# A change to a kernel

A Trainium2 kernel in raw Bass. Each change is traced through the code before it is run; then its result is given, and at the end why.

## The inputs

From the reference program:

~~~python
D_MODEL = 1024
BATCH = 1
SEQ = 256
DEPTH = 2
EPS = 1e-6
D_FF = 2816
CONV_WIDTH = 4
D_RG = D_MODEL // 2
RG_BLOCKS = 8
RG_C = 8.0
ML_HEADS = 4
D_ML = D_MODEL // 2
ML_HEAD_DIM = D_ML // ML_HEADS
ML_CHUNK = 128
D_AB_IN = 2 * D_RG + 4 * D_ML + 2 * ML_HEADS
NSA_HEADS = 16
NSA_GROUPS = 4
NSA_HEAD_DIM = 64
NSA_KV = NSA_GROUPS * NSA_HEAD_DIM
NSA_WIDTH = NSA_HEADS * NSA_HEAD_DIM
CMP_BLOCK = 32
CMP_STRIDE = 16
CMP_HIDDEN = 256
SEL_BLOCK = 64
SEL_TOPN = 8
WINDOW = 256
NSA_QBLOCK = 64
NSA_BRANCHES = 3
D_NSA_IN = NSA_WIDTH + 6 * NSA_KV + NSA_BRANCHES * NSA_HEADS
FORCED_SCORE = 1e6
N_EVEN = (DEPTH + 1) // 2
N_ODD = DEPTH // 2
PLE_DIM = 256
Q_BLOCK = 128
MLA_HEADS = 8
MLA_Q_LORA = 384
MLA_KV_LORA = 256
MLA_NOPE = 64
MLA_ROPE = 32
MLA_V = 64
MLA_QK = MLA_NOPE + MLA_ROPE
ROPE_THETA = 10000.0
GDN_HEADS = 4
GDN_DK = 128
GDN_DV = 128
GDN_CONV = 4
GDN_CHUNK = 64
GDN_KW = GDN_HEADS * GDN_DK
GDN_VW = GDN_HEADS * GDN_DV
GDN_CONV_CH = 2 * GDN_KW + GDN_VW
def setup_inputs(seed=0):
    out = dict(first_inputs(seed))
    for name, value in second_inputs(seed + 1).items():
        if name != "x":
            out[name + "_2"] = value
    return out
def setup_inputs(seed=0):
    import zlib
    import numpy as np
    out = dict(_drawn_inputs(seed))
    spreads = {}
    factors = {'rg_b_r': 8.0,
     'rg_b_i': 8.0,
     'ml_conv_b': 3.748,
     'ml_b_i': 200.0,
     'nsa_pe_k': 5.193,
     'nsa_k_b1': 8.0,
     'nsa_v_b1': 5.232,
     'nsa_b_gate': 2.873,
     'ln_ffn1_2': 3.174,
     'mla_q_a_norm_2': 8.0,
     'mla_kv_a_norm_2': 6.59,
     'mla_q_norm_2': 8.0,
     'mla_k_norm_2': 8.0,
     'gdn_out_norm_2': 10.957,
     'dsa_q_norm_2': 99.048,
     'dsa_k_norm_2': 31.201,
     'dsa_kidx_norm_2': 49.915,
     'ln_ffn2_2': 3.887,
     'ln_ple_2': 161.804}
    for name, (base, spread) in spreads.items():
        noise = np.random.default_rng([zlib.crc32(name.encode()), seed]).standard_normal(out[name].shape)
        drawn = base * np.exp(spread * noise) if base else spread * noise
        out[name] = jnp.asarray(drawn.astype(out[name].dtype))
    for name, factor in factors.items():
        out[name] = (out[name] * factor).astype(out[name].dtype)
    return out
~~~

## The kernel

This version passes the check below. Parts that the changes do not touch are left out, as marked.

~~~python
import numpy as np
import concourse.bass as bass
from concourse import mybir
from collections import namedtuple
from contextlib import ExitStack
F32 = mybir.dt.float32
I32 = mybir.dt.int32
R32 = mybir.dt.float32r
ALU = mybir.AluOpType
ACT = mybir.ActivationFunctionType
# ... lines 11 to 17 stand in the diff
BIG = -1e30
EPS = 1e-6
ROOT = 64.0 / 9
# ... lines 21 to 23 left out
def plan():
# ... lines 25 to 29 left out
    p += two("ab_x") + plain("ab_if", 64) + two("ab_q", "ab_k", "ab_v", "ab_g", "ab_o") + cross("ab_w")
    p += ffn("f2.0") + ffn("f1.1")
    both = lambda r: plain(f"nsa_kw1.{r}", 1024) + plain(f"nsa_vw1.{r}", 1024)
# ... lines 33 to 54 left out
    at, out = 0, {}
# ... lines 56 to 61 left out
        self.at, self.sem, self.names = {}, {}, []
# ... lines 63 to 70 left out
    def wait_ge(self, *names):
        for name in names if self.e is not None else ():
            sem, val = self.b.at[name]
            if self.met.get(sem, 0) < val:
                self.met[sem] = val
                self.e.wait_ge(self.b.sem[sem], val)
# ... lines 77 to 81 left out
    def done(self, inst, inc, sem=None, by=1):
# ... lines 83 to 90 left out
class Vec(Lane):
    pool = False
    def tt(self, out, a, b, op, inc=None, back=1):
        self.hold(back)
        self.done(self.e and self.e.tensor_tensor(out, a, b, op), inc)
    def ts(self, out, a, s1, s2, op0, op1, inc=None, back=1):
# ... lines 97 to 101 left out
    def stt(self, out, a, s, b, op0, op1, inc=None, back=1):
        self.hold(back)
        self.done(self.e and self.e.scalar_tensor_tensor(out, a, s, b, op0, op1), inc)
    def cp(self, out, a, inc=None, back=1):
        self.hold(back)
        self.done(self.e and self.e.tensor_copy(out, a), inc)
    def rec(self, out, a, inc=None, back=1):
        self.hold(back)
        self.done(self.e and self.e.reciprocal(out, a), inc)
    def red(self, out, a, op, inc=None, back=1, negate=False):
        self.hold(back)
        self.done(self.e and self.e.tensor_reduce(out, a, AX.X, op, negate=negate), inc)
    def scan(self, out, a, b, init, op0, op1, inc=None, back=1):
        self.hold(back)
        self.done(self.e and self.e.tensor_tensor_scan(out, a, b, init, op0, op1), inc)
    def sumsq(self, junk, a, acc, inc=None, back=1):
# ... lines 118 to 120 left out
    def least(self, out, a, b, scale, acc, inc=None, back=1):
# ... lines 122 to 124 left out
    def set(self, out, v, inc=None, back=1):
        self.hold(back)
        self.done(self.e and self.e.memset(out, v), inc)
    def max8(self, out, a, inc=None, back=1):
        self.hold(back)
        self.done(self.e and self.e.max(out, a), inc)
    def strike(self, out, m, a, v, inc=None, back=1):
# ... lines 132 to 135 left out
    def rsqrt1(self, y, x, t, inc=None):
        self.tt(t, y, y, MUL)
        self.stt(t, t, 0.5, x, MUL, MUL)
        self.stt(y, t, 1.5, y, SUB, MUL, inc=inc)
    def rsqrt2(self, y, x, t, inc=None):
# ... lines 141 to 143 left out
        self.stt(y, t, 5.0, y, ADD, MUL, inc=inc)
    def rsqrt(self, y, x, t, inc=None):
# ... lines 146 to 148 left out
    def dma(self, dst, src, sem, inc=None):
        self.done(self.e and self.e.dma_start(dst, src), inc, sem, 16)
class Scal(Lane):
    def act(self, out, a, f, inc=None, back=1, **kw):
        self.hold(back)
        self.done(self.e and self.e.activation(out, a, f, **kw), inc)
    def dma(self, dst, src, sem, inc=None):
        self.done(self.e and self.e.dma_start(dst, src), inc, sem, 16)
class Mats(Lane):
    def mm(self, out, l, r, start, stop, inc=None):
        inst = self.e and self.e.matmul(out, l, r, start=start, stop=stop)
        if inc is not None:
            self.done(inst, inc)
    def tr(self, out, a, ident, inc=None):
        inst = self.e and self.e.transpose(out, a, ident)
        if inc is not None:
            self.done(inst, inc)
    def mm3(self, out, lh, ll, rh, rl, start, stop, inc=None):
        self.mm(out, lh, rh, start, False)
        self.mm(out, lh, rl, False, False)
        self.mm(out, ll, rh, False, stop, inc)
# ... lines 170 to 174 left out
        self.q, self.ends, self.before = list(range(len(self.aps))), [()] * len(self.aps), {}
    def take(self, use):
        k = self.q.pop(0)
        assert self.where.setdefault(use, k) == k, use
        self.before[use] = self.ends[k]
        return use
    def free(self, use):
        return self.before[use]
    def give(self, use, *ends):
        k = self.where[use]
        self.q.append(k)
        self.ends[k] = ends
# ... lines 187 to 189 left out
def build(nc, wts, vecs, rows4, rowb, cons, rgw, xin, out):
    ctx = ExitStack()
    with ctx:
        sb = lambda n, s, dt=F32: ctx.enter_context(nc.sbuf_tensor(n, s, dt))
# ... lines 194 to 200 left out
        HHt, HLt = sb("HHt", [128, 768], R32), sb("HLt", [128, 768], R32)
# ... lines 202 to 206 left out
        ps = Banks([ctx.enter_context(nc.psum_tensor(f"ps{i}", [128, 512], F32))[:, :] for i in range(8)])
        book = Book()
        def v3(ap, a):
            return ap.rearrange("p (a b) -> p a b", a=a)
# ... lines 211 to 214 left out
        def each(ap, n, m):
            return ap.unsqueeze(2).to_broadcast([ap.shape[0], n, m])
        X = v3(Xt[:, :], 2)
        XB = v3(XBt[:, :], 8)
        XH, XL = XB[:, :, 0:256], XB[:, :, 256:512]
# ... lines 220 to 223 left out
        hs = lambda h: slice(h * 128, h * 128 + 128)
        IDN, ONES, CAUS = con("ident"), con("ones"), con("caus")
# ... lines 226 to 231 left out
        def sm(n):
            a = fill["small"]
            fill["small"] = a + n
            assert a + n <= 1024, a + n
            return small[:, a:a + n]
# ... lines 237 to 261 left out
        def raw(name):
            if name in ("ab_if", "ev_ab"):
                return work[:, 19072:19136]
            a = AT[name] % NSLOT * SLOT + (1024 if name[:7] == "nsa_vw1" else 0)
            return ring[:, a:a + COLS[name]]
        def wide(name):
            o = POS[name] % 2 * SLOT
            return WH[:, o:o + COLS[name]], WL[:, o:o + COLS[name]]
# ... lines 270 to 291 left out
        def flipped(t, kt):
            return f"{t}.xl{kt // 2}" if kt % 2 else f"{t}.xl{kt // 2}.0"
        def on_pool(name, part):
            return part == 1 and COLS[name] == 2048 and name not in BUSY
        def hi(A, name, which=None):
# ... lines 297 to 306 left out
        def lo(E, name, which=None):
            for part in (parts(name) if which is None else which) if name else ():
                if part in parts(name) and f"{name}:lo{part}" not in E.mine and on_pool(name, part) == E.pool:
                    wh, wl, w = cut(name, part)
                    E.wait_ge(f"{name}:hi{part}")
                    E.tt(wl, w, wh.bitcast(F32), SUB, inc=f"{name}:lo{part}")
# ... lines 313 to 316 left out
        def cm_pe(P, piece, t, head=None, between=None):
# ... lines 318 to 320 left out
            for kts in (range(2), range(2, 4), range(4, 8)) if head else (range(8),):
                for u in range(2):
                    P.wait_ge(f"{piece}:lo{u}")
                    for kt in kts:
                        P.wait_ge(flipped(t, kt))
# ... lines 326 to 333 left out
        def tms_pe(P, pieces, nk, n, t, between=None, head=None, halves=False):
            last = pieces[-1]
            for i in range(2):
                ps.take(f"{last}/{i}")
            if halves:
                ps.take(f"{last}/b")
            for c, piece in enumerate(pieces):
                wh, wl = wide(piece)
                for js in (range(2), range(2, nk)) if head and c == 0 else (range(nk),):
                    for i in range(2):
                        P.wait_ge(*ps.free(f"{last}/{i}"))
                        if halves and i:
                            P.wait_ge(f"{piece}:lo0", f"{piece}:lo1", *ps.free(f"{last}/b"))
                            for e in range(2):
                                for j in js:
                                    kt, ws = c * nk + j, slice(j * n + e * 256, j * n + e * 256 + 256)
                                    P.mm3(ps[f"{last}/{'b' if e else i}"][:, 0:256], XH[:, kt, hs(i)], XL[:, kt, hs(i)], wh[:, ws], wl[:, ws],
                                          kt == 0, kt == 7, inc=(piece if e else f"{piece}:b") if j == nk - 1 else f"{piece}:a" if e and j == 1 else None)
                            continue
                        for j in js:
                            kt = c * nk + j
                            for part in range((j * n + n - 1) // 1024 + 1):
                                P.wait_ge(f"{piece}:lo{part}")
                            P.wait_ge(flipped(t, kt))
                            key = (piece if i else f"{piece}:i0") if j == nk - 1 else f"{piece}:a" if i and nk == 4 and j == 1 else None
                            P.mm3(ps[f"{last}/{i}"][:, 0:n], XH[:, kt, hs(i)], XL[:, kt, hs(i)], wh[:, j * n:j * n + n],
                                  wl[:, j * n:j * n + n], kt == 0, kt == 7, inc=key)
                        if between:
                            between(P, c, i)
                    if head and c == 0 and js[0] == 0:
                        head.pe(P, 1)
            for i in range(2):
                ps.give(f"{last}/{i}", f"{last}.e{i}")
            if halves:
                ps.give(f"{last}/b", f"{last}.e1")
# ... lines 369 to 379 left out
        def in_dve(V, t, q, src, back=1):
# ... lines 381 to 408 left out
        def last_dve(V, t):
            lo(V, ahead(f"{t}_w0.1"), (0,))
            for n in range(2):
                for i in range(2):
                    xv = X[:, i, n * 512:n * 512 + 512]
                    V.wait_ge(f"{t}_w{n}.1" + ("" if i else ":i0"))
# ... lines 415 to 439 left out
        def embed_pe(P, li, n, i, use, key):
            ps.take(use)
            P.wait_ge(f"pl_p_{li}:lo", *ps.free(use))
            for kt in range(2):
                P.wait_ge(f"pl_i_{li}:lo{kt}")
                ws = slice(n * 512, n * 512 + 512)
                P.mm3(ps[use], PH[:, kt, hs(i)], PLO[:, kt, hs(i)], embed_wide(WH, kt)[:, ws], embed_wide(WL, kt)[:, ws], kt == 0, kt == 1,
                      inc=key if kt else None)
        n_ss, n_x, n_r, n_h, n_t, n_q, n_s4, n_s5, n_f = sm(2), sm(2), sm(2), sm(2), sm(2), sm(2), sm(4), sm(4), sm(2)
        DG, RB = work[:, NW - 512:NW - 256], work[:, NW - 256:NW]
        follow = {}
        def flip_pe(P, t, src, half, key):
            for q in (2 * half, 2 * half + 1):
                ps.take(f"{t}.tr{q}")
            for i in range(2):
                P.wait_ge(key(i, half))
                for q in (2 * half, 2 * half + 1):
                    P.wait_ge(*ps.free(f"{t}.tr{q}"))
                    for u in range(2):
                        kt = 2 * q + u
                        P.tr(ps[f"{t}.tr{q}"][:, u * 256 + i * 128:u * 256 + i * 128 + 128], src[:, i, hs(kt)], IDN,
                             inc=f"{t}.tr{q}" if u and i else None)
            for q in (2 * half, 2 * half + 1):
                ps.give(f"{t}.tr{q}", f"{t}.xl{q}")
        def flip_act(A, t, g, half, amid=None):
            for q in (2 * half, 2 * half + 1):
                if amid and q % 2:
                    amid(A)
                A.wait_ge(f"{t}.tr{q}")
                for u in range(2):
                    kt = 2 * q + u
                    A.act(XH[:, kt, :], ps[f"{t}.tr{q}"][:, u * 256:u * 256 + 256], ACT.Copy, scale=g[:, kt:kt + 1],
                          inc=f"{t}.xh{q}" if u else None, back=2 if kt else 1)
        def flip_dve(V, t, g, q):
            V.wait_ge(f"{t}.xh{q}")
            for u in range(2):
                kt = 2 * q + u
                V.stt(XL[:, kt, :], ps[f"{t}.tr{q}"][:, u * 256:u * 256 + 256], g[:, kt:kt + 1], XH[:, kt, :].bitcast(F32),
                      MUL, SUB, inc=flipped(t, kt), back=2 if u else 1)
        def flip_pool(G, t):
            for q in range(4):
                sl = slice(2 * q, 2 * q + 2)
                G.wait_ge(f"{t}.xl{q}")
                G.tt(XF[:, sl, :], XH[:, sl, :].bitcast(F32), XL[:, sl, :].bitcast(F32), ADD, inc=f"{t}.xf" if q == 3 else None,
                     back=2 if q else 1)
        def unscaled(t, g, prev, rows, whole=False):
# ... lines 486 to 488 left out
            def act(A, early=None, amid=None, late=None, between=None):
                def square(half, i):
                    A.wait_ge(f"{prev}.x{i}{half}")
                    A.act(SQ4[:, half, i, :], X[:, i, half * 512:half * 512 + 512], ACT.Square,
                          accum_out=n_s4[:, 2 * half + i:2 * half + i + 1], inc=(f"{t}.sq" if half else f"{t}.sqa") if i else None)
                flip_act(A, t, g, 0, amid)
                if early:
# ... lines 496 to 511 stand in the diff
                if q in (4, 5):
                    V.wait_ge(f"{t}.sq")
                    V.tt(n_ss, n_s4[:, 0:2], n_s4[:, 2:4], ADD)
                    V.ts(n_x, n_ss, ROOT / 1024, ROOT * EPS, MUL, ADD)
                    V.rsqrt0(n_r, n_x)
                if q in (4, 6):
                    V.rsqrt1(n_r, n_x, n_t)
                    V.rsqrt2(n_r, n_x, n_t, inc=f"{t}.nr")
                    for i in range(2) if rows else ():
                        V.ts(DG[:, hs(i)], IDN, n_r[:, i:i + 1], None, MUL, None, inc=f"{t}.dg" if i else None, back=1 + i)
            follow[prev] = Stage(pe, act, dve, (lambda G: flip_pool(G, t)) if whole else None)
            return follow[prev]
        def unscaled2(t, g, prev):
# ... lines 525 to 527 left out
            def act(A):
                norm.act(A)
                for n in range(2):
                    for i in range(2):
                        A.wait_ge(f"{t}.gx{i}{n}")
                        A.act(SQ4[:, n, i, :], quarter(GX, n, i), ACT.Square, accum_out=n_s5[:, 2 * n + i:2 * n + i + 1],
                              inc=f"{t}.sq2" if n and i else None)
# ... lines 535 to 540 left out
            def dve(V, q):
# ... lines 542 to 545 left out
                if q == 4:
# ... lines 547 to 554 left out
                    V.rsqrt(n_r, n_ss, n_t, inc=f"{t}.nr")
                    for i in range(2):
                        V.ts(DG[:, hs(i)], IDN, n_r[:, i:i + 1], None, MUL, None, inc=f"{t}.dg" if i else None, back=1 + i)
# ... lines 558 to 561 left out
        def row_pe(P, t, use=None):
            bank = use or ps.take(f"{t}.rb")
            P.wait_ge(f"{t}.dg", *ps.free(bank))
            P.mm(ps[bank][:, 0:256], ONES, DG, True, True, inc=f"{t}.rb")
            if use is None:
                ps.give(bank, f"{t}.rbe")
        def row_dve(V, t, use=None):
            V.wait_ge(f"{t}.rb")
            V.cp(RB, ps[use or f"{t}.rb"][:, 0:256], inc=f"{t}.rbe")
        def softplus_dve(V, t, step, dst, x, t1, t2, t3, inc=None):
# ... lines 572 to 593 left out
        hbr, hbi, c4, gqk, nea, dnb, dib = sm(4), sm(4), sm(4), sm(1), sm(1), sm(8), sm(8)
# ... lines 595 to 629 left out
        def ffn(t, g, prev):
# ... lines 631 to 634 left out
            first = t == "f1.0"
# ... lines 636 to 666 left out
            def product(P, j, u, kts):
                piece, use = f"{t}.{j}", f"{t}.{'gu'[u]}{j}"
                wh, wl = wide(piece)
                for kt in kts:
                    P.wait_ge(flipped(t, kt))
# ... lines 672 to 693 left out
            def opening_pe(P, kts, keys):
# ... lines 695 to 702 left out
                for kt in kts:
                    P.wait_ge(flipped(t, kt))
# ... lines 705 to 710 left out
            def joint_pe(P):
# ... lines 712 to 723 left out
                for kt in range(2):
                    P.wait_ge(flipped(t, kt))
# ... lines 726 to 781 left out
            def act(A):
                if first:
                    norm.act(A, early=lambda A: start_act(A, "b"), amid=lambda A: start_act(A, "a"), late=lambda A: start_act(A, "c"),
                             between=lambda A, part: hi(A, f"{t}.1", (part,)))
                else:
                    hi(A, f"{t}.0", (0, 1))
                    norm.act(A)
                hi(A, f"{t}.1", (1,) if after else (0, 1))
                for j in range(NFF):
                    nx2, b = ahead(f"{t}.{j}"), j % 2
                    if j >= NARROW:
                        A.wait_ge(f"{t}.{j}:g")
                        A.act(LW[:, b, 0:256], ps[f"{t}.g{j}"][:, 256:512], ACT.Copy, inc=f"{t}.gl{j}")
                    hi(A, nx2, (0,) if j else (0, 1))
                    A.wait_ge(f"{t}.gm{j}")
                    A.act(SG[:, b, :], GU[:, b, 0:256], ACT.Silu, inc=f"{t}.sg{j}")
                    if j < NFF - 1:
                        hi(A, f"{t}.{j}", (2,))
                    if j >= NARROW:
                        A.wait_ge(f"{t}.{j}:u")
                        A.act(LW[:, b, 256:512], ps[f"{t}.u{j}"][:, 256:512], ACT.Copy, inc=f"{t}.ul{j}")
                    if j < NFF - 1:
                        hi(A, nx2, (1,))
                    if j < NFF - 1:
                        A.wait_ge(f"{t}.h{j}")
                        if j >= 2:
                            A.wait_ge(f"{t}.{j - 2}:d")
                        A.act(HH[:, b, :], H[:, b, :], ACT.Copy, inc=f"{t}.hh{j}")
                    else:
                        split_last_act(A, 0)
                        for i in range(2):
                            A.wait_ge(f"{t}.h{j}{i}")
                            A.act(HH[:, 2, hs(i)], H[:, b, hs(i)], ACT.Copy, inc=f"{t}.hh{j}{i}")
                        split_last_act(A, 1)
                        hi(A, nx2, (1,))
                    if first:
                        params_act(A, j)
                    if t == "g1.0" and j in (6, 7):
                        A.wait_ge(f"{t}.nf")
                        A.act(X[:, j - 6, :], GX[:, j - 6, :], ACT.Copy, scale=n_f[:, j - 6:j - 5], inc=f"{t}.xf{j}")
            def dve(V):
                if first:
# ... lines 824 to 829 left out
                for q in range(3 if first else 1, 4):
# ... lines 831 to 834 left out
                    norm.dve(V, 4)
                elif after:
# ... lines 837 to 844 stand in the diff
                for j in range(NFF):
                    nx2, b = ahead(f"{t}.{j}"), j % 2
# ... lines 847 to 849 left out
                    if j < NARROW:
# ... lines 851 to 861 left out
                    if j < NFF - 1:
                        if j < NARROW:
# ... lines 864 to 872 left out
                        V.tt(HL[:, b, :], H[:, b, :], HH[:, b, :].bitcast(F32), SUB, inc=f"{t}.hl{j}")
                        if first:
# ... lines 875 to 879 left out
                V.ts(n_q, n_r, 0.5, None, MUL, None)
# ... lines 881 to 887 left out
                for i in range(2):
                    V.wait_ge(f"{t}.hh{j}{i}")
                    V.tt(HL[:, 2, hs(i)], H[:, b, hs(i)], HH[:, 2, hs(i)].bitcast(F32), SUB, inc=f"{t}.hl{j}{i}")
# ... lines 891 to 1012 left out
        def out_quarter(P, t, q, n, i):
# ... lines 1014 to 1017 left out
            wh, wl = wide(piece)
            P.wait_ge(f"{piece}:lo{q % 2}", f"{t}.yl{q}")
            for j in (q % 2 * 2, q % 2 * 2 + 1):
                kt, ws = q // 2 * 4 + j, slice(j * 512, j * 512 + 512)
                P.mm3(ps[use], XH[:, kt, hs(i)], XL[:, kt, hs(i)], wh[:, ws], wl[:, ws], kt == 0, kt == 7,
                      inc=(piece if i else f"{piece}:i0") if j == 3 else f"{piece}:a" if i and j == 1 else None)
# ... lines 1024 to 1031 left out
        def ab_mixer(prev):
# ... lines 1033 to 1038 left out
            R = lambda i, a=0, b=256, n=4: at(4096 + i * 256, 256)[0:n, a:b]
# ... lines 1040 to 1043 left out
            Q, K, OO, KW = v3(at(8224, 1024), 4), v3(at(9248, 1024), 4), v3(at(10272, 1024), 2), at(11296, 512)
            UU, GX, GA, T1 = [v3(at(11808 + 1024 * k, 1024), 4) for k in range(4)]
            BD = at(15904, 1024).rearrange("p (w t m) -> p w t m", w=2, t=4)
# ... lines 1047 to 1053 stand in the diff
            col = lambda qn, c, h: COL[:, (qn * 2 + c) * 4 + h:(qn * 2 + c) * 4 + h + 1]
            m0, nm0 = sm(1)[0:4, :], sm(1)[0:4, :]
            dd, sq, x4, y4, t4 = sm(8), sm(8), sm(8), sm(8), sm(8)
            place = {"ab_x": (XPX, XC, vec("rg_conv_w"), vec("rg_conv_b"), 4, 0),
# ... lines 1058 to 1080 stand in the diff
                for i in range(2):
                    P.mm(ps["ab.rw"][0:4, hs(i)], SP[:, i * 4:i * 4 + 4], triT, True, True)
                for i in range(2):
                    o = ps["ab.rw"][0:4, 256 + i * 128:384 + i * 128]
                    P.mm(o, IT[:, i * 4:i * 4 + 4], IDN, True, False)
# ... lines 1086 to 1089 left out
                P.mm(ps["ab.cl"][:, 0:8], IDN, IT, True, False)
                P.mm(ps["ab.cl"][:, 0:8], triT, SP, False, True, inc="ab.cl")
                ps.give("ab.cl", "ab.nc")
            def col_pe(P):
                ps.take("ab.col")
                P.wait_ge("ab.r7", *ps.free("ab.col"))
                for qn in range(2):
                    for c in range(2):
                        o = (qn * 2 + c) * 4
                        P.tr(ps["ab.col"][:, o:o + 4], R(3 + qn, c * 128, c * 128 + 128), IDN[0:4, 0:4],
                             inc="ab.col" if qn and c else None)
                ps.give("ab.col", "ab.col.e")
            def stretch_pe(P, c):
                cast_pe(P, f"ab.m{c}", R(2, c * 128, c * 128 + 128), f"ab.m{c}.e", "ab.r5")
# ... lines 1104 to 1118 left out
            def kt_pe(P):
                ps.take("ab.kt")
                P.wait_ge("ab_k.0.si", "ab_k.1.si", *ps.free("ab.kt"))
                for h in range(4):
                    P.tr(ps["ab.kt"][:, hs(h)], K[:, h, 0:128], IDN, inc="ab.kt" if h == 3 else None)
# ... lines 1124 to 1138 left out
            def state_pe(P):
                two_heads_pe(P, "ab.c", "ab.c", lambda o, h, inc: P.mm(o, KW[:, hs(h)], V1[:, 0, h, :], True, True, inc),
                             "ab.kw", "ab_v.1.e0", "ab_v.1.e1")
            def inner_pe(P, c):
                two_heads_pe(P, f"ab.tv{c}", f"ab.tv{c}", lambda o, h, inc: P.mm(o, EX[c][:, hs(h)], V1[:, c, h, :], True, True, inc),
                             f"ab.pe{c}")
            def cross_pe(P):
# ... lines 1146 to 1162 stand in the diff
                P.wait_ge(f"ab.hn{c}", *ps.free(use))
                for h in range(4):
                    P.tr(ps[use][:, hs(h)], HT[:, hs(4 * c + h)], IDN, inc=use if h == 3 else None)
                ps.give(use, f"ab.ylb{c}")
            def first_pe(P, n, i):
                piece, use = f"{t}_w{n}.0", f"{t}.w{n}{i}"
                ps.take(use)
                wh, wl = wide(piece)
                P.wait_ge(f"{piece}:lo0", f"{t}.yl0", *ps.free(use))
                for kt in range(2):
                    ws = slice(kt * 512, kt * 512 + 512)
                    P.mm3(ps[use], YH[:, kt, hs(i)], YL[:, kt, hs(i)], wh[:, ws], wl[:, ws], kt == 0, False,
                          inc=f"{piece}:a" if i and kt else None)
            def back_pe(P, n, i, js=range(4)):
                piece, use = f"{t}_w{n}.1", f"{t}.w{n}{i}"
                wh, wl = wide(piece)
                for j in js:
                    ws = slice(j * 512, j * 512 + 512)
                    P.wait_ge(f"{piece}:lo{j // 2}", f"ab.ylb{i}")
                    P.mm3(ps[use], XH[:, 4 + j, hs(i)], XL[:, 4 + j, hs(i)], wh[:, ws], wl[:, ws], False, j == 3,
                          inc=(piece if i else f"{piece}:i0") if j == 3 else f"{piece}:a" if i and j == 1 else None)
                if 3 in js:
                    ps.give(use, f"{t}.x{i}{n}")
            def pe(P):
                cm_pe(P, "ab_x.0", t, norm)
                cm_pe(P, "ab_x.1", t, between=lambda P: row_pe(P, t))
# ... lines 1189 to 1196 left out
                tms_pe(P, ("ab_v.0", "ab_v.1"), 4, 512, t, between=beside_values_pe)
# ... lines 1198 to 1201 left out
                state_pe(P)
                cm_pe(P, "ab_g.1", t)
# ... lines 1204 to 1211 stand in the diff
                    if n:
                        results_pe(P, 0)
# ... lines 1214 to 1247 left out
                          back=4)
            def gated_act(A, piece, D, f):
# ... lines 1250 to 1260 stand in the diff
                    A.act(XH[:, 4 + h, hs(i)], ps[f"ab.ht{i}"][:, hs(h)], ACT.Copy, scale=vec("ml_norm")[:, h:h + 1],
                          inc=f"ab.yhb{i}" if h == 3 else None, back=4 if h else 1)
            def act(A):
                hi(A, "ab_x.0")
# ... lines 1265 to 1284 stand in the diff
                taps_act(A, "ab_q.1")
                hi(A, ahead("ab_k.0"))
# ... lines 1287 to 1290 left out
                A.act(R(3), R(3), ACT.Exp)
                A.act(R(4, 128, 256), R(2, 128, 256), ACT.Exp, scale=-1.0, bias=m0, back=2)
                A.act(R(4, 0, 128), R(1, 0, 128), ACT.Exp, bias=nm0, inc="ab.r7", back=3)
# ... lines 1294 to 1301 left out
                hi(A, ahead("ab_v.0"))
# ... lines 1303 to 1306 left out
                for i in range(2):
                    A.wait_ge("ab_v.1" if i else "ab_v.1:i0")
                    A.act(V1[:, i, :, 0:128], v3(ps[f"ab_v.1/{i}"], 4), ACT.Copy, scale=n_r[:, i:i + 1], inc=f"ab_v.1.e{i}")
# ... lines 1310 to 1328 left out
                hi(A, ahead("ab_o.0"), (0,))
                A.wait_ge("ab.ya0")
                A.act(YH, Y8[:, 0:2, :], ACT.Copy, inc=f"{t}.yh0")
                hi(A, ahead("ab_o.0"), (1,))
                for j in range(8):
                    if j == 4:
                        A.wait_ge("ab.tc0.e", "ab.tc1.e")
                    A.act(HT[:, hs(j)], TOT[:, j, 0:128], ACT.Square, accum_out=sq[:, j:j + 1], inc="ab.hs" if j == 7 else None,
# ... lines 1337 to 1344 stand in the diff
                hi(A, ahead("ab_w0.0"), (1,))
                hi(A, ahead("ab_w1.0"), (0,))
# ... lines 1347 to 1364 left out
            def back_lo_dve(V, i):
                V.wait_ge(f"ab.yhb{i}")
                for h in range(4):
                    V.stt(XL[:, 4 + h, hs(i)], ps[f"ab.ht{i}"][:, hs(h)], vec("ml_norm")[:, h:h + 1], XH[:, 4 + h, hs(i)].bitcast(F32), MUL, SUB,
                          inc=f"ab.ylb{i}" if h == 3 else None, back=4 if h else 1)
            def dve(V):
# ... lines 1371 to 1376 left out
                V.set(BD, 0.0)
                V.set(XPX[:, :, 0:4], 0.0)
# ... lines 1379 to 1385 stand in the diff
                taps_dve(V, "ab_x.0")
                conv_rows_dve(V, "ab_x.1")
                lo(V, ahead("ab_x.1"))
                taps_dve(V, "ab_x.1")
# ... lines 1390 to 1396 stand in the diff
                softplus_dve(V, t, 1, SP, NF, g1, g2, g3)
                conv_rows_dve(V, "ab_q.1")
# ... lines 1399 to 1407 left out
                V.scan(R(2, 0, 128), r0[0:4, 0:128], R(1, 0, 128), -3e38, ADD, MAX)
                V.tt(m0, R(2, 127, 128), R(0, 127, 128), SUB)
                V.ts(nm0, R(2, 127, 128), -1.0, None, MUL, None, back=2)
                V.scan(R(2, 128, 256), r0[0:4, 0:128], R(1, 128, 256), m0, ADD, MAX, back=2)
                V.tt(R(3), R(0), R(2), SUB, inc="ab.r5")
# ... lines 1413 to 1422 left out
                for c in range(2):
                    V.wait_ge(f"ab.m{c}")
                    for h in range(4):
                        V.ts(EX[c][:, hs(h)], ps[f"ab.m{c}"][:, hs(h)], NC[:, c * 4 + h:c * 4 + h + 1], 0.0, SUB, MAX,
                             inc=f"ab.m{c}.e" if h == 3 else None, back=4 if h else 1)
                lo(V, ahead("ab_v.0"))
# ... lines 1429 to 1431 left out
                for part in range(2):
                    hi_dve(V, ahead("ab_v.1"), part)
                    lo(V, ahead("ab_v.1"), (part,))
# ... lines 1435 to 1458 left out
                lo(V, ahead("ab_o.0"), (0,))
                V.wait_ge(f"{t}.yh0")
                V.tt(YL, Y8[:, 0:2, :], YH.bitcast(F32), SUB, inc=f"{t}.yl0")
                lo(V, ahead("ab_o.0"), (1,))
# ... lines 1463 to 1466 left out
                lo(V, ahead("ab_o.1"), (0,))
                V.wait_ge("ab.hs")
                V.tt(sq, sq, dd, MUL)
                V.tt(sq, sq, dd, MUL)
# ... lines 1471 to 1478 stand in the diff
                              back=8 if j else 1)
                    if not c:
                        lo(V, ahead("ab_o.1"), (1,))
# ... lines 1482 to 1486 left out
                for i in range(2):
                    for n in range(2):
                        xv = X[:, i, n * 512:n * 512 + 512]
                        V.wait_ge(f"{t}_w{n}.1" + ("" if i else ":i0"))
# ... lines 1491 to 1502 left out
        def nsa_mixer(prev):
# ... lines 1504 to 1512 left out
            VC, BM = buf(1024), sm(8)
            GT = v3(sm(96), 2)
            PC = v3(buf(480), 2)
            PCT = v3(buf(512), 2)
            mx, sx = sm(16), sm(16)
# ... lines 1518 to 1521 left out
            PT, st = buf(2 * 768).rearrange("p (k e c) -> p k e c", k=2, e=2), v3(sm(36), 3)
# ... lines 1523 to 1525 left out
            def values_pe(P, c, i):
                piece, use = f"nsa_v.{c}", f"nsa_v.1/{i}"
                wh, wl = wide(piece)
# ... lines 1529 to 1623 left out
            def heads_act(A):
                for n in range(NP + 3):
# ... lines 1626 to 1650 left out
                    if n == 0:
                        A.wait_ge("nsa_v.1:i0")
# ... lines 1653 to 1662 left out
            def heads_dve(V):
                for n in range(NP + 3):
# ... lines 1665 to 1704 left out
                    for w, i, step in ((0, 0, 14), (0, 1, 14), (1, 0, 15), (1, 1, 16)):
                        if n == step:
                            xv = X[:, i, w * 512:w * 512 + 512]
                            V.wait_ge(f"nsa_w{w}.0" + ("" if i else ":i0"))
# ... lines 1709 to 1774 left out
            def act(A):
                norm.act(A)
                for piece in ("nsa_c0", "nsa_c1", "nsa_q0.0", "nsa_q0.1"):
                    hi(A, ahead(piece))
                for i in range(2):
                    A.wait_ge(f"nsa_gt{i}.e")
                    A.act(GT[:, i, :], GT[:, i, :], ACT.Tanh, scale=0.5, inc=f"nsa.gt{i}")
                A.wait_ge("nsa_kw1.3")
                A.act(HT, ps["nsa.hh"][:, 0:256], ACT.Copy, inc="nsa.hh.e")
                hi(A, ahead("nsa_q1.0"))
                hi(A, ahead("nsa_q1.1"))
                A.wait_ge("nsa.g1")
                A.act(T1, T1, ACT.Tanh, scale=GELU, inc="nsa.g2")
                hi(A, ahead("nsa_k0.0"))
                for i in range(2):
                    A.wait_ge(f"nsa.cm{i}")
                    A.act(PC[:, i, :], PC[:, i, :], ACT.Exp, inc=f"nsa.ce{i}")
                hi(A, ahead("nsa_k1.0"))
                hi(A, ahead("nsa_v.0"))
                heads_act(A)
                in_act(A, t, 3, OT, "nsa.ot7", "nsa.ot6")
                last_act(A, t)
# ... lines 1797 to 1901 left out
        def even_mixer(prev):
# ... lines 1903 to 1927 left out
            R = [at(1536, 256)[0:4, :], at(1792, 256)[0:4, :], at(16640, 256)[0:4, :]]
# ... lines 1929 to 1933 left out
            GC, BC = sm(1), sm(8)
# ... lines 1935 to 1957 left out
            def kv_pe(P):
# ... lines 1959 to 1961 left out
                for kts in (range(2), range(2, 4), range(4, 8)):
                    for i in range(2):
                        P.wait_ge(*ps.free(f"ev.kv{i}"))
                        for kt in kts:
                            P.wait_ge(f"ev_kv:lo{kt // 3}", flipped(t, kt), *(("ev_ab:lo",) if kt == 0 else ()))
# ... lines 1967 to 1980 left out
            def consts_pe(P):
                ps.take("ev.bc")
                P.wait_ge(*ps.free("ev.bc"))
# ... lines 1984 to 2291 left out
            def act(A):
                norm.act(A, early=gate_columns_act)
                hi(A, ahead("ev_kv"), (1,))
                A.wait_ge(f"{t}.nr")
                for i in range(2):
                    A.wait_ge("ev_kv" if i else "ev_kv:i0")
# ... lines 2298 to 2301 left out
                A.wait_ge("ev.bc")
# ... lines 2303 to 2321 left out
                for i in range(2):
                    A.wait_ge("ev_q" if i else "ev_q:i0")
# ... lines 2324 to 2492 left out
            def dve(V):
# ... lines 2494 to 2561 left out
                V.wait_ge("ev.kp")
# ... lines 2563 to 2610 left out
                for i in range(2):
                    for n in range(2):
                        xv = X[:, i, n * 512:n * 512 + 512]
                        V.wait_ge(f"{t}_w{n}.1" + ("" if i else ":i0"))
# ... lines 2615 to 2644 left out
        def odd_mixer(prev):
# ... lines 2646 to 2667 left out
            def index_key_pe(P):
                wh, wl = [kx_wide(W).rearrange("p k e d -> p k (e d)") for W in (WH, WL)]
                ps.take("od_kx")
                P.wait_ge("od_kx:lo0", *ps.free("od_kx"))
# ... lines 2672 to 2704 left out
            def sums_pe(P, use, tiles, first=True):
                if first:
                    ps.take(use)
                P.wait_ge(f"{tiles}.e", *ps.free(use))
# ... lines 2709 to 2713 left out
            def between(P, piece):
                if piece == "od_q0.0":
                    sums_pe(P, "od.ks", "od_kv.0")
                    ps.give("od.ks", "od.ks.e")
                if piece == "od_q1.0":
                    sums_pe(P, "od.qs", "od_q0.0")
                    key_scale_pe(P)
                if piece == "od_q1.1":
                    sums_pe(P, "od.qs", "od_q0.1", False)
                    sums_pe(P, "od.qs", "od_q1.0", False)
                    ps.give("od.qs", "od.qs.e")
# ... lines 2725 to 2783 left out
            def act(A):
# ... lines 2785 to 2798 left out
                for i in range(2):
                    A.wait_ge("od_kv.1" if i else "od_kv.1:i0")
# ... lines 2801 to 2912 left out
        def ple(t, li, prev):
# ... lines 2914 to 2934 left out
            def act(A):
                norm.act(A)
                for n in range(2):
                    hi(A, ahead(gate(n)[0]), (0, 1))
                    if n == 0:
                        if not li:
                            embed_rows_act(A, 0, f"{prev}.{NFF - 1}:d")
                            embed_act(A, 0)
                        hi(A, ahead(gate(n)[1]))
                    for i in range(2):
                        last = gate(n)[1]
                        A.wait_ge(f"{last}:b" if li and n and i else last if i else f"{last}:i0", f"{t}.nh")
                        if li and n and i:
                            for c in range(2):
                                s = slice(c * 256, c * 256 + 256)
                                A.wait_ge(last if c else f"{last}:b")
                                A.act(TH[:, n, i, s], ps[f"{last}/{'b' if c else i}"][:, 0:256], ACT.Tanh, scale=n_h[:, i:i + 1],
                                      inc=f"{last}.e{i}" if c else f"{last}.eb", back=1 + c)
                            continue
                        A.act(TH[:, n, i, :], ps[f"{last}/{i}"], ACT.Tanh, scale=n_h[:, i:i + 1], inc=f"{last}.e{i}")
# ... lines 2955 to 3148 left out
def _layout(inp):
    D = 1024
    def kp(w):
        return w.reshape(w.shape[0] // 128, 128, w.shape[1]).transpose(1, 0, 2)
    def flat(a):
        return a.reshape(128, -1)
    def tiles(w):
        a = kp(w)
        return flat(a.reshape(128, a.shape[1], -1, 128).transpose(0, 2, 1, 3))
    def ffn(tag, gu, dn, out):
        g, u, d = kp(gu[:, :2816]), kp(gu[:, 2816:]), kp(dn)
        for j in range(NFF):
            c = slice(j * 128, j * 128 + 128)
            out[f"{tag}.{j}"] = [flat(g[:, :, c]), flat(u[:, :, c]), flat(d[:, j, :])]
    def halves(tag, w, out):
        a = kp(w)
        out[tag + "0"], out[tag + "1"] = [flat(a[:, :, :512])], [flat(a[:, :, 512:])]
    o = {}
    for i in range(2):
# ... lines 3168 to 3171 left out
        pg = kp(inp["ple_w_gate_2"][i])
        o[f"pl_g0_{i}"], o[f"pl_g1_{i}"] = [flat(pg[:, :, :512])], [flat(pg[:, :, 512:])]
        o[f"pl_i_{i}"] = [flat(kp(inp["ple_w_in_2"][i]))]
        o[f"pl_p_{i}"] = [flat(kp(inp["p_2"][i, 0].T))]
# ... lines 3176 to 3182 stand in the diff
    heads = [4 * (s // 8 * 2 + s % 2) + s // 2 % 4 for s in range(16)]
    wq = w[:, 0:1024].reshape(D, 16, 64)[:, heads].reshape(D, 1024)
    wo = inp["nsa_w_out"][0].reshape(16, 64, D)[heads].reshape(D, D)
    o["nsa_q0"], o["nsa_q1"] = [tiles(wq[:, 0:512])], [tiles(wq[:, 512:1024])]
    o["nsa_k0.0"], o["nsa_k1.0"] = [tiles(w[:, 1536:1792])], [tiles(w[:, 2048:2304])]
    for name, c in (("nsa_c0", 1024), ("nsa_c1", 1280)):
        a = w[:, c:c + 256].reshape(D, 4, 1, 64)
        o[name] = [tiles(np.concatenate([a, a], axis=2).reshape(D, 512))]
    o["nsa_v"] = [flat(np.concatenate([kp(w[:, 1792:2048]), kp(w[:, 2304:2560])], axis=2))]
    o["nsa_gt"] = [flat(kp(w[:, 2560:2608]))]
    o["nsa_kw1"], o["nsa_vw1"] = [flat(kp(inp["nsa_k_w1"][0]))], [flat(kp(inp["nsa_v_w1"][0]))]
    o["nsa_w2"] = [flat(kp(inp["nsa_k_w2"][0])), flat(kp(inp["nsa_v_w2"][0]))]
# ... lines 3195 to 3197 left out
    o["ev_q"], o["ev_kv"] = [flat(kp(w[:, 0:384]))], [flat(kp(w[:, 384:672]))]
    o["ev_gq"], o["ev_gk"], o["ev_gv"] = [tiles(w[:, 672:1184])], [tiles(w[:, 1184:1696])], [tiles(w[:, 1696:2208])]
    o["ev_z"], o["ev_ab"] = [tiles(w[:, 2208:2720])], [flat(kp(w[:, 2720:2728]))]
    o["ev_qup"], o["ev_kvup"] = [flat(kp(inp["mla_w_q_up_2"][0]))], [flat(kp(inp["mla_w_kv_up_2"][0]))]
    halves("ev_w", inp["even_w_out_2"][0], o)
    w = inp["odd_w_in_2"][0]
    o["od_q0"], o["od_q1"] = [tiles(w[:, 0:512])], [tiles(w[:, 512:1024])]
    o["od_kv"] = [tiles(w[:, 1024:1280]), flat(kp(w[:, 1280:1536]))]
    o["od_ix"], o["od_kx"] = [tiles(w[:, 1536:2048])], [flat(kp(w[:, 2048:2120]))]
# ... lines 3207 to 3209 left out
    at = 0
# ... lines 3211 to 3275 left out
~~~

## The check

Each version is built for the chip and then run in the instruction-level simulator with its race detector on. The run must end, and the outputs must be finite and agree with the reference within bounds. A version can fail by a data race, a semaphore race, a deadlock, NaN or inf, wrong values, a read of memory that it has not written, or a refusal by the build. The simulator fills memory that was never written with NaN and refuses most reads of bytes that still belong to an earlier tile. The race detector takes semaphore waits and drains, with what follows from them, as order. Queue order serves between TensorE's matmuls and transposes, except in the row-tile case below; on another engine it does not order a compute instruction's write after an earlier compute instruction's read, whatever the distance. It also counts as data races, when nothing orders them, two engines on one PSUM bank and 32-partition quadrant, reads included; two matmuls from different row tiles of one tiling mode into one bank and quadrant; and two Pool instructions in which different Q7 cores both read or both write the same 16 partitions, the cores being counted from each operand's start partition. A wait on an engine's compute instruction covers its earlier compute instructions. Most reads of SBUF or PSUM bytes last written under another tensor's name are refused, padding included.

## Change 1, to the kernel above

~~~diff
--- before.py
+++ after.py
@@ -11,7 +11,7 @@
 AX = mybir.AxisListType
 MUL, ADD, SUB, MAX, MIN = ALU.mult, ALU.add, ALU.subtract, ALU.max, ALU.min
 NFF = 22
-NARROW = 2
+NARROW = 1
 SLOT = 3072
 NSLOT = 3
 NW = 20000
@@ -496,16 +496,16 @@
                     early(A)
                 if late:
                     flip_act(A, t, g, 1, late)
+                if between:
+                    between(A, 0)
                 square(0, 0)
                 square(0, 1)
                 if between:
-                    between(A, 0)
+                    between(A, 1)
                 square(1, 0)
                 if not late:
                     flip_act(A, t, g, 1)
                 square(1, 1)
-                if between:
-                    between(A, 1)
             def dve(V, q):
                 if q < 4:
                     flip_dve(V, t, g, q)
@@ -837,8 +837,7 @@
                     lo(V, f"{t}.1", (0, 1))
                     norm.dve(V, 4)
                 else:
-                    if first:
-                        lo(V, f"{t}.1", (0,))
+                    lo(V, f"{t}.1", (0, 1) if first else ())
                     norm.dve(V, 5)
                     lo(V, f"{t}.1", (0, 1))
                     norm.dve(V, 6)
@@ -1047,7 +1046,7 @@
             C0 = at(15904, 516)
             TOT, HT = v3(at(16928, 1032), 8), at(17960, 1024)
             V1 = at(17960, 1032).rearrange("p (i h e) -> p i h e", i=2, h=4)
-            IFT, IFR = v3(sm(16), 2), R(5, n=8)
+            IFT, IFR = v3(sm(16), 2), at(5376, 512)[0:16, :]
             IT, NF, SP, g1, g2, g3, BC = [sm(8) for _ in range(7)]
             NC, COL = sm(8), sm(16)
             pair = lambda ap: v3(ap, 2)
@@ -1058,23 +1057,24 @@
                      "ab_q": (XPQ, Q, vec("ml_conv_w"), vec("ml_conv_b"), 8, 0),
                      "ab_k": (XPQ, K, vec("ml_conv_w"), vec("ml_conv_b"), 8, 4)}
             triT, SQ = con("triT"), 128.0 ** -0.5
-            wif, wil = HHt[:, 0:64], HLt[:, 0:64]
+            WI16 = v3(HHt[:, 0:128], 8)
+            wif, wil = WI16[:, :, 0:8], WI16[:, :, 8:16]
             YH, YL = v3(HHt[:, 0:512], 2), v3(HLt[:, 0:512], 2)
             def if_pe(P):
                 ps.take("ab_if")
                 P.wait_ge("ab_if:lo", *ps.free("ab_if"))
                 for kt in range(8):
-                    c = slice(kt * 8, kt * 8 + 8)
-                    P.mm3(ps["ab_if"][0:8, 0:256], wif[:, c], wil[:, c], XH[:, kt, :], XL[:, kt, :], kt == 0, kt == 7,
-                          inc="ab_if" if kt == 7 else None)
+                    P.mm(ps["ab_if"][0:16, :], WI16[:, kt, :], XB[:, kt, :], kt == 0, kt == 7, inc="ab_if" if kt == 7 else None)
                 ps.give("ab_if", "ab.ifr")
             def if_turn_pe(P):
                 ps.take("ab.ift")
                 P.wait_ge("ab.ifr", *ps.free("ab.ift"))
-                P.mm(ps["ab.ift"][:, 16:24], ONES[0:4, :], dib[0:4, :], True, True)
-                for i in range(2):
-                    P.tr(ps["ab.ift"][:, i * 8:i * 8 + 8], IFR[0:8, hs(i)], IDN[0:8, 0:8], inc="ab.ift" if i else None)
-                ps.give("ab.ift", "ab.ife")
+                P.mm(ps["ab.ift"][:, 48:56], ONES[0:4, :], dib[0:4, :], True, True)
+                for i in range(2):
+                    P.tr(ps["ab.ift"][:, i * 24:i * 24 + 16], IFR[0:16, hs(i)], IDN[0:16, 0:16])
+                    P.tr(ps["ab.ift"][:, i * 24 + 16:i * 24 + 24], IFR[0:8, 256 + i * 128:384 + i * 128], IDN[0:8, 0:8],
+                         inc="ab.ift" if i else None)
+                ps.give("ab.ift", "ab.ife", "ab.bc")
             def rows_pe(P):
                 ps.take("ab.rw")
                 P.wait_ge("ab.sp", *ps.free("ab.rw"))
@@ -1146,17 +1146,6 @@
                 two_heads_pe(P, "ab.tc", "ab.tc",
                              lambda o, h, inc: P.mm(o, Q[:, h, hs(1)], C0[:, h * 129:h * 129 + 129], True, True, inc),
                              "ab.c0.e", "ab.c1.e")
-            def output_gate_pe(P, q):
-                piece = f"ab_o.{q}"
-                ps.take(piece)
-                P.wait_ge(*ps.free(piece), f"{piece}:lo0", f"{piece}:lo1")
-                wh, wl = [w.rearrange("p (u k c) -> p k u c", u=2, k=8) for w in wide(piece)]
-                for i in range(2):
-                    for kt in range(8):
-                        P.wait_ge(flipped(t, kt))
-                        P.mm3(ps[piece][:, i * 256:i * 256 + 256], XH[:, kt, hs(i)], XL[:, kt, hs(i)], wh[:, kt], wl[:, kt], kt == 0, kt == 7,
-                              inc=(piece if i else f"{piece}:i0") if kt == 7 else None)
-                ps.give(piece, f"{piece}.e")
             def results_pe(P, c):
                 use = f"ab.ht{c}"
                 ps.take(use)
@@ -1204,8 +1193,7 @@
                 for c in range(2):
                     inner_pe(P, c)
                 cross_pe(P)
-                for q in range(2):
-                    output_gate_pe(P, q)
+                tms_pe(P, ("ab_o.0", "ab_o.1"), 4, 512, t)
                 for n in range(2):
                     for i in range(2):
                         first_pe(P, n, i)
@@ -1250,11 +1238,11 @@
                 q = int(piece[-1])
                 A.wait_ge(f"{piece}.e")
                 A.act(D[:, 2 * q:2 * q + 2, :], D[:, 2 * q:2 * q + 2, :], f, inc=f"{piece}.th")
-            def output_gate_act(A, q):
-                for i in range(2):
-                    A.wait_ge(f"ab_o.{q}" if i else f"ab_o.{q}:i0")
-                    A.act(OO[:, i, q * 256:q * 256 + 256], ps[f"ab_o.{q}"][:, i * 256:i * 256 + 256], ACT.Sigmoid, scale=n_r[:, i:i + 1],
-                          inc=f"ab_o.{q}.e" if i else None, back=1 + i)
+            def output_gate_act(A):
+                A.wait_ge(f"{t}.nr")
+                for i in range(2):
+                    A.wait_ge("ab_o.1" if i else "ab_o.1:i0")
+                    A.act(OO[:, i, :], ps[f"ab_o.1/{i}"], ACT.Sigmoid, scale=n_r[:, i:i + 1], inc=f"ab_o.1.e{i}", back=1 + i)
             def turned_act(A, i):
                 A.wait_ge(f"ab.ht{i}")
                 for h in range(4):
@@ -1265,20 +1253,17 @@
                 norm.act(A)
                 hi(A, "ab_x.1")
                 A.wait_ge("ab_if:ld")
-                A.act(wif, raw("ab_if"), ACT.Copy, inc="ab_if:hi")
+                A.act(wif, v3(raw("ab_if"), 8), ACT.Copy, inc="ab_if:hi")
                 hi(A, ahead("ab_x.0"))
                 taps_act(A, "ab_x.0")
                 hi(A, ahead("ab_x.1"))
                 taps_act(A, "ab_x.1")
                 A.wait_ge("ab_if")
-                A.act(IFR[0:8, :], ps["ab_if"][0:8, 0:256], ACT.Copy, inc="ab.ifr")
+                A.act(IFR, ps["ab_if"][0:16, :], ACT.Copy, inc="ab.ifr")
                 hi(A, ahead("ab_q.0"))
                 taps_act(A, "ab_q.0")
-                A.wait_ge(f"{t}.nr", "ab.ift")
-                A.act(BC, ps["ab.ift"][:, 16:24], ACT.Copy)
-                for i in range(2):
-                    A.act(IFT[:, i, :], ps["ab.ift"][:, i * 8:i * 8 + 8], ACT.Copy, scale=n_r[:, i:i + 1], inc="ab.ife" if i else None,
-                          back=2)
+                A.wait_ge("ab.ift")
+                A.act(BC, ps["ab.ift"][:, 48:56], ACT.Copy, inc="ab.bc")
                 softplus_act(A, t, 1, g1, g2, g3)
                 softplus_act(A, t, 2, g1, g2, g3)
                 hi(A, ahead("ab_q.1"))
@@ -1337,8 +1322,7 @@
                           back=4 if j else 1)
                 in_act(A, t, 1, Y8, "ab.ya1", "ab_o.1")
                 hi(A, ahead("ab_o.1"), (0,))
-                for q in range(2):
-                    output_gate_act(A, q)
+                output_gate_act(A)
                 hi(A, ahead("ab_o.1"), (1,))
                 hi(A, ahead("ab_w0.0"), (0,))
                 turned_act(A, 0)
@@ -1379,7 +1363,7 @@
                 V.set(XPQ[:, :, 0:4], 0.0, inc="ab.z")
                 lo(V, "ab_x.1")
                 V.wait_ge("ab_if:hi")
-                V.tt(wil, raw("ab_if"), wif.bitcast(F32), SUB, inc="ab_if:lo")
+                V.tt(wil, v3(raw("ab_if"), 8), wif.bitcast(F32), SUB, inc="ab_if:lo")
                 row_dve(V, t)
                 conv_rows_dve(V, "ab_x.0")
                 lo(V, ahead("ab_x.0"))
@@ -1390,7 +1374,10 @@
                 conv_rows_dve(V, "ab_q.0")
                 lo(V, ahead("ab_q.0"))
                 taps_dve(V, "ab_q.0")
-                V.wait_ge("ab.ife")
+                V.wait_ge("ab.ift")
+                V.red(IFT, ps["ab.ift"][:, 0:48].rearrange("p (i a g) -> p i g a", i=2, a=3), ADD, inc="ab.ife")
+                V.tt(IFT, IFT, each(n_r, 2, 8), MUL)
+                V.wait_ge("ab.bc")
                 V.stt(pair(NF), IFT[:, :, 4:8], -1.0, over(BC[:, 4:8], 2, 4), MUL, SUB)
                 V.tt(pair(IT), IFT[:, :, 0:4], over(BC[:, 0:4], 2, 4), ADD, back=2)
                 softplus_dve(V, t, 0, SP, NF, g1, g2, g3)
@@ -1471,8 +1458,8 @@
                 V.ts(x4, sq, ROOT / 128, ROOT * EPS, MUL, ADD)
                 V.rsqrt(y4, x4, t4)
                 V.tt(y4, y4, dd, MUL)
-                V.wait_ge("ab_o.0.e", "ab_o.1.e")
                 for c in range(2):
+                    V.wait_ge(f"ab_o.1.e{c}")
                     for h in range(4):
                         j = 4 * c + h
                         V.stt(HT[:, hs(j)], TOT[:, j, 0:128], y4[:, j:j + 1], OO[:, c, hs(h)], MUL, MUL, inc=f"ab.hn{c}" if h == 3 else None,
@@ -3176,7 +3163,7 @@
     w = inp["ab_w_in"][0]
     o["ab_x"], o["ab_g"] = [tiles(w[:, 0:512])], [tiles(w[:, 512:1024])]
     o["ab_q"], o["ab_k"] = [tiles(w[:, 1024:1536])], [tiles(w[:, 1536:2048])]
-    o["ab_v"], o["ab_o"] = [flat(kp(w[:, 2048:2560]))], [tiles(w[:, 2560:3072])]
+    o["ab_v"], o["ab_o"] = [flat(kp(w[:, 2048:2560]))], [flat(kp(w[:, 2560:3072]))]
     o["ab_if"] = [flat(kp(w[:, 3072:3080]))]
     halves("ab_w", inp["ab_w_out"][0], o)
     w = inp["nsa_w_in"][0]
~~~

### Trace

Step 1. The diff in order.
- `NARROW` goes from 2 to 1, so chunk j=1 of each ffn takes the wide path with `LW`.
- In `unscaled.act`, `between(A, 0)` and `between(A, 1)` move ahead of squares. For `f1.0` they issue `hi` of `f1.0.1`.
- In ffn `dve`, `lo` of `{t}.1` covers both parts before `norm.dve(V, 5)` when `first`.
- `IFR` grows from 8 x 256 to 16 x 512 at work column 5376.
- `WI16` is `HHt[:, 0:128]` as 8 x 16. `wil` moves from `HLt` to `HHt`.
- `if_pe` issues 8 matmuls into [16, 512].
- `if_turn_pe` does four transposes plus one bias matmul at columns 48:56. The bank is given back with `ab.ife` and `ab.bc`.
- `output_gate_pe` gives way to `tms_pe` over `ab_o.0`, `ab_o.1`. `output_gate_act` reads two banks.
- In `act`, the scaled `IFT` copies go. `BC` stays with its own key `ab.bc`.
- In `dve`, `V.red` reads `ab.ift` and a multiply by `n_r` follows.
- The wait on the gate becomes `ab_o.1.e{c}` inside the loop, and the layout of `ab_o` becomes `flat(kp(...))`.

Step 2. `NARROW = 1`. The printed Scalar lines at j=1 wait `{t}.1:g`, write `LW[:, 1, 0:256]`, then wait `{t}.1:u` and write `LW[:, 1, 256:512]`. The PE and Vector sides (672 to 693, 847 to 872) are left out, so whether they follow at j=1 cannot be read here. No fault shows in the printed lines.

Step 3. Could moving `between` close a cycle? The Scalar order for `f1.0` becomes `hi` part 0, square(0,0), square(0,1), `hi` part 1, square(1,0), square(1,1). Vector does `lo` parts 0 and 1, which wait `:hi0` and `:hi1`, and only then `norm.dve(V, 5)`, which waits `{t}.sq`. Part 1's `hi` now precedes the last squares and needs none of Vector's later work in any printed line. The body of `hi` is left out. The printed waits run one way only, from Scalar to Vector.

Step 4. The weights. `wif` is `WI16[:, :, 0:8]`, [128, 8, 8] with row step 16, and `v3(raw("ab_if"), 8)` is [128, 8, 8]: shapes match. Scalar writes it before `ab_if:hi`. Vector writes `wil`, columns 8:16 of each group, after `ab_if:hi`, and increments `ab_if:lo`, on which PE waits. Is `HHt[:, 64:128]` still being read by the previous ffn? Scalar's write stands behind `norm.act`, whose squares wait on `{prev}.x{i}{half}`. Those keys name the X results that follow the down products, so Vector inherits that order through `ab_if:hi`. The later write of `YH` over these columns comes on Scalar after its wait on `ab_if`.

Step 5. `if_pe`. For kt=0, 3 and 7 the stationary is [128, 16], the moving `XB[:, kt, :]` is [128, 512] and the output is [16, 512] fp32, 2048 bytes, exactly one bank. `start` is True at kt=0 only. Rows 0:8 hold wh·xh and wh·xl; rows 8:16 hold wl·xh and wl·xl. The readers of XL are the same as before.

Step 6. `IFR` spans 5376 to 5888, against 5376 to 5632 before. What else sits at 5632 to 5888 cannot be read here, since lines 1040 to 1043 and others are left out. The printed `R` uses name rows 0 to 4 only, which end at 5376, so no overlap is shown.

Step 7. The transposes. For i=0, columns 0:16 take `IFR[0:16, 0:128]` and 16:24 take `IFR[0:8, 256:384]`. For i=1, columns 24:40 take `IFR[0:16, 128:256]` and 40:48 take `IFR[0:8, 384:512]`. The bias lands at 48:56. Per i the 24 columns are wh·xh, wl·xh, wh·xl, so `(i a g) -> p i g a` with a=3 reduced gives [128, 2, 8], the shape of `IFT`. All operands start at partition 0, hence one row tile. PE increments `ab.ift` on the last transpose, which covers its earlier instructions. The arithmetic holds.

Step 8. Who reads bank `ab.ift`, and in what order? Scalar:
`A.wait_ge("ab.ift")`
`A.act(BC, ps["ab.ift"][:, 48:56], ACT.Copy, inc="ab.bc")`
Vector:
`V.wait_ge("ab.ift")`
`V.red(IFT, ps["ab.ift"][:, 0:48]..., ADD, inc="ab.ife")`
`V.tt(IFT, IFT, each(n_r, 2, 8), MUL)`
`V.wait_ge("ab.bc")`
Both reads cover partitions 0 to 127 of one bank and both are released by the same increment. The wait on `ab.bc` comes two instructions after the reduce, so it orders Scalar's read only before the `stt`. Before the change Scalar made all reads of this bank, and Vector saw only `IFT` after `ab.ife`.

Step 9. Does something else order the two? Vector before Scalar: Scalar would need a wait on `ab.ife` or later, and between its `ab.ift` wait and the copy there is none. Scalar before Vector: Vector would have to have waited, directly or through another engine, on a Scalar key at or after `ab.bc`. Its preceding work is `lo(V, ahead("ab_q.0"))` and `taps_dve(V, "ab_q.0")`; their Scalar partners, `hi(A, ahead("ab_q.0"))` and `taps_act(A, "ab_q.0")`, stand before the copy in Scalar's stream. The next Scalar work, `softplus_act` step 1, stands after it. `hold` on each engine concerns only that engine's own instructions. Nothing orders them.

Step 10. Does a read beside a read count? The Trainium skill's PSUM page says ScalarE and VectorE on one bank and quadrant at once raise `PSUM_COLLISION`, reads against reads included and disjoint columns too. The check counts the same pair as a data race. Columns 48:56 against 0:48 therefore give no protection. That is a finding.

Step 11. The removed wait on `{t}.nr` in Scalar. The copy into `V1` uses `n_r` before `output_gate_act` waits for it. But Vector computes `n_r` in the norm, ahead of `taps_dve` and the softplus, and Scalar's printed waits on later Vector work (such as `ab.ya0`) cover the gate. For `V1`, lines 1287 to 1306 are left out; PE's `ab_v.1` needs `ab_v.1:lo`, which Vector makes after `n_r`, and Scalar waits `ab_v.1`. That order holds.

Step 12. The output gate. `tms_pe` takes two banks, runs ab_o.0 for i=0 and 1, then ab_o.1, kt 0 to 7, with `start` at kt=0 and `stop` at kt=7. `flat(kp(...))` gives 512 columns per kt, 4 kt per piece, matching `wh[:, j*512:...]`. `ab_o.1.e0` and `.e1` are incremented by Scalar and waited on by Vector for c=0 and 1; the old `ab_o.q.e` keys have no printed waiter left.

Step 13. Weighing. The unordered pair of reads on bank `ab.ift`, Scalar's `BC` copy and Vector's `red`, is present on every run. The unseen items, `NARROW` and the work columns, are only possibilities. The forecast is a data race by PSUM bank conflict on that pair.

Verdict before the run: it fails with a data race (chance of passing: 4 in 100).

### Result

The version failed with a data race.

~~~text
PsumBankConflict: PSUM bank conflict (core 0): DVE READ(ps1) and the earlier Activation READ(ps1) both use PSUM bank 1, partitions 0-31, and nothing orders them: the earlier instruction is Activation instruction #205 and engine DVE is only synchronized with Activation instructions through #204.
Prior Instruction I-14189 : ACT Activation wait:S[scalar_done]>=203 out=[dt.float32@small_set+140:[[1024, 128], [1, 8]]] in=[dt.float32@ps1_set+48:[[512, 128], [1, 8]], 0, 1, 0] func=ActivationFunctionType.Copy  update:S[scalar_done]++1
Current Instruction I-19735 : DVE TensorReduce wait:S[vector_done]>=284 out=[dt.float32@small_set+76:[[1024, 128], [1, 16]]] in=[dt.float32@ps1_set:[[512, 128], [24, 2], [1, 8], [8, 3]]] op=AluOpType.add axis=AxisListType.X negate=False  update:S[vector_done]++1
~~~

## Trying a fix

Steps 8 to 10 found it: Activation #205 is the `BC` copy (`ps1_set+48`), the DVE TensorReduce is `V.red`, and DVE's order stops at #204. A repair can order the two reads; waiting on `ab.bc` before `V.red` does so.

~~~diff
--- before.py
+++ after.py
@@ -1375,8 +1375,7 @@
                 lo(V, ahead("ab_q.0"))
                 taps_dve(V, "ab_q.0")
-                V.wait_ge("ab.ift")
+                V.wait_ge("ab.ift", "ab.bc")
                 V.red(IFT, ps["ab.ift"][:, 0:48].rearrange("p (i a g) -> p i g a", i=2, a=3), ADD, inc="ab.ife")
                 V.tt(IFT, IFT, each(n_r, 2, 8), MUL)
-                V.wait_ge("ab.bc")
                 V.stt(pair(NF), IFT[:, :, 4:8], -1.0, over(BC[:, 4:8], 2, 4), MUL, SUB)
                 V.tt(pair(IT), IFT[:, :, 0:4], over(BC[:, 0:4], 2, 4), ADD, back=2)
~~~

The reduce now starts after Scalar's copy has completed, so the two reads of the bank cannot overlap. The wait closes no cycle in the printed lines: the copy needs only `ab.ift`, and the kernel before the change held Vector at this place for `ab.ife`, a later Scalar key. The bank is still released by both `ab.ife` and `ab.bc`. What remains is a hidden fault in the work columns of `IFR`, the `NARROW` path or the gate's weights. Chance of passing: 85 in 100.

The patched version passed the check.

The run confirms that with the reads ordered the version passes; it was not run on a chip. The patch cures the fault and keeps every other edit of the change. Scalar could instead wait for `ab.ife` before the copy; that was not run. The wait on `ab.ift` is now implied by `ab.bc`.

## Why change 1 failed

The deciding rule stands in the check and the Trainium skill's PSUM page: two engines may not use one bank and 32-partition quadrant unordered, two reads included. Before the change Scalar made all three reads of this bank, and Vector met `IFT` and `BC` in SBUF, after `ab.ife`.

A chip would be harmed if the two overlap (not run): by that page it raises `PSUM_COLLISION` and mostly returns wrong data.

The trace in hindsight. Step 8 decided it, with steps 9 and 10. Step 11 misstates one detail: lines 1287 to 1306 are not all left out, since 1291 to 1293 and 1302 are printed; its conclusion does not depend on this. Step 2 makes the same slip: of lines 847 to 872, lines 850, 862 and 863 are printed, and 850 and 863 test `j < NARROW`, so Vector's branch does follow the constant at j=1; only the bodies of the branches are left out. The last sentence of step 8 leaves out `BC`, which Vector also read in SBUF after `ab.ife`.

Step 2 (the left-out parts of the PE and Vector sides), step 3 (the body of `hi`), step 4 (where the `{prev}.x{i}{half}` keys are incremented), step 6 (lines next to `IFR`) and part of step 11 (where Vector computes `n_r` and makes the `lo` of `ab_v.1`, and which engine makes `ab.ya0`) rested on left-out lines. The patched version keeps all of those edits and passed, so their doubts close for the simulator; that says nothing about the chip there. The trace named no second fault, and the run showed none.

To carry over. When two engines use one PSUM bank in a common 32-partition quadrant, check that waits or drains order the two accesses themselves, not merely the later use of a result, even where both only read and their columns are disjoint.
